# A change to a kernel

A Trainium2 kernel in raw Bass. Each change is traced through the code before it is run; then its result is given, and at the end why.

## The inputs

From the reference program:

~~~python
D_MODEL = 1024
BATCH = 1
SEQ = 256
DEPTH = 1
HEAD_DIM = 64
Q_BLOCK = 128
RMS_EPS = 1e-6
NEG_INF = -1e30
FORCE_SCORE = 1e9
N_BUCKETS = 32
BUCKET_EXACT = 16
BUCKET_MAX_DIST = 2048
A_HEADS = 4
A_CMP_LEN = 32
A_CMP_STRIDE = 16
A_PHI_HIDDEN = 128
A_SEL_BLOCK = 64
A_SEL_TOPK = 16
A_WINDOW = 512
B_GROUPS = ((128, 1), (512, 4), (2048, 16))
B_HEADS_PER_GROUP = 2
B_HEADS = B_HEADS_PER_GROUP * len(B_GROUPS)
C_HEADS = 4
D_HEADS = 4
D_Q_LORA = 256
D_KV_LORA = 128
D_NOPE = 64
D_ROPE = 32
D_VDIM = 64
ROPE_THETA = 10000.0
D_FF = 2816
FFN_CONV_WIDTH = 3
N_BRANCHES = 4
IN_SPLITS = (
    A_HEADS * HEAD_DIM,
    6 * HEAD_DIM,
    3 * A_HEADS,
    3 * B_HEADS * HEAD_DIM,
    3 * C_HEADS * HEAD_DIM,
    C_HEADS,
    D_Q_LORA,
    D_KV_LORA,
    D_ROPE,
)
D_IN = sum(IN_SPLITS)
A_OUT = A_HEADS * HEAD_DIM
B_OUT = B_HEADS_PER_GROUP * HEAD_DIM
C_OUT = C_HEADS * HEAD_DIM
D_OUT = D_HEADS * D_VDIM
DEPTH_2 = 2
CHUNK = 64
N_MEM = 256
EPS = 1e-6
IDX_HEADS = 8
def setup_inputs(seed=0):
    out = dict(first_inputs(seed))
    for name, value in second_inputs(seed + 1).items():
        if name != "x":
            out[name + "_2"] = value
    return out
def setup_inputs(seed=0):
    import zlib
    import numpy as np
    out = dict(_drawn_inputs(seed))
    spreads = {}
    factors = {'mla_q_norm': 3.219,
     'l0_ffn1_norm_2': 7.658,
     'l0_mix_norm_2': 3.895,
     'l0_a_q_norm_2': 8.0,
     'l0_a_k_norm_2': 8.0,
     'l0_idx_k_norm_2': 6.261,
     'l0_b_q_norm_2': 8.0,
     'l0_b_k_norm_2': 8.0,
     'l0_b_lq1_2': 8.0,
     'l0_b_lk1_2': 8.0,
     'l0_b_lq2_2': 21.416,
     'l0_b_subln_2': 8.0,
     'l0_mem_norm_2': 8.0,
     'l0_mem_src_norm_2': 8.0,
     'l0_mem_q_norm_2': 8.0,
     'l0_mem_k_norm_2': 8.0,
     'l0_ffn2_norm_2': 8.0,
     'l1_ffn1_norm_2': 8.0,
     'l1_mix_norm_2': 8.0,
     'l1_c_q_norm_2': 8.0,
     'l1_c_k_norm_2': 8.0,
     'l1_c_rel_bias_2': 4.272,
     'l1_mem_norm_2': 8.0,
     'l1_mem_src_norm_2': 8.0,
     'l1_mem_q_norm_2': 8.0,
     'l1_mem_k_norm_2': 8.0,
     'l1_ffn2_norm_2': 32.293,
     'l0_b_lk2_2': 8.0}
    for name, (base, spread) in spreads.items():
        noise = np.random.default_rng([zlib.crc32(name.encode()), seed]).standard_normal(out[name].shape)
        drawn = base * np.exp(spread * noise) if base else spread * noise
        out[name] = jnp.asarray(drawn.astype(out[name].dtype))
    for name, factor in factors.items():
        out[name] = (out[name] * factor).astype(out[name].dtype)
    return out
~~~

## The kernel

This version passes the check below. Parts that the changes do not touch are left out, as marked.

~~~python
import math
import numpy as np
import concourse.bass as bass
from concourse import mybir
F32 = mybir.dt.float32
F32R = mybir.dt.float32r
ACT = mybir.ActivationFunctionType
ALU = mybir.AluOpType
AX = mybir.AxisListType
P = 128
S = 256
NB = S // P
D = 1024
KT = D // P
DH = 64
FF = 2816
FT = FF // P
# ... lines 18 to 20 left out
HALF = 512
SLOT = 2048
RING = 4
# ... lines 24 to 46 left out
CONST = Columns(ident=P, upto=P, ones=P, causal=S, cmp_mask=30, cmp_valid=2, cos=2 * 16, sin=2 * 16)
TABLE = Columns(hot_rel=TOE, hot_t5=TOE, rel_mask=TOE)
PARAM = Columns(mla_q=2, mla_kv=1, a_q=1, a_k=1, idx_k=1, b_q=1, b_k=1, subln=1, c_q=1, c_k=1,
# ... lines 50 to 53 left out
def constants():
    c = np.zeros((P, CONST.n), np.float32)
    p = np.arange(P)
    CONST(c, "ident")[:] = np.eye(P)
# ... lines 58 to 84 left out
class Matrix:
    def __init__(self, first, count, width):
        self.first, self.count, self.width = first, count, width
        self.per = SLOT // width
        self.slots = -(-count // self.per)
    def slot(self, i):
        return self.first + i // self.per
    def offset(self, i):
        return i % self.per * self.width
# ... lines 94 to 102 left out
def first_in_columns():
# ... lines 104 to 115 left out
    rows = (h64(kv, 3) + h64(kv, 5) + list(range(640, 652)) + list(range(b + 768, b + 1152))
            + list(range(c + 512, c + 768)) + list(range(2572, 2576)) + list(range(2576, 2992)))
    return tiles, rows
# ... lines 119 to 122 left out
def stream_plan():
    plan = [("in_t", 15 * KT, P), ("in_n", 3 * KT, HALF), ("mla", 3, HALF), ("phi", 32, P)]
    for i in range(4):
        plan += [(f"branch{i}", 2 if i == 1 else 4, HALF), (f"gate{i}", 2 * KT, HALF)]
    plan += [("w_o", 2 * KT, HALF), ("up", FT * 2 * KT, P), ("down", 2 * FT, HALF)]
    for layer in range(2):
        plan += [(f"up1_{layer}", FT * 2 * KT, P), (f"down1_{layer}", 2 * FT, HALF)]
        if layer == 0:
            plan += [("even", 7 * KT, HALF), ("even_tail", KT, S), ("even_out", 2 * KT, HALF)]
        else:
            plan += [("odd", 6 * KT, HALF), ("odd_out", 2 * KT, HALF)]
        plan += [(f"wkv{layer}", 2 * KT, HALF), (f"wq{layer}", KT, HALF), (f"wo{layer}", 8, HALF)]
        plan += [(f"up2_{layer}", FT * 2 * KT, P), (f"down2_{layer}", 2 * FT, HALF)]
    out, first = {}, 0
    for name, count, width in plan:
        out[name] = Matrix(first, count, width)
        first += out[name].slots
    return out, first
def pack_stream(x):
    plan, slots = stream_plan()
    out = np.zeros((slots, P, SLOT), np.float32)
    def pairs(g, u):
        g, u = by_chunk(g, P), by_chunk(u, P)
        return [piece for f in range(FT) for piece in g[f * KT:(f + 1) * KT] + u[f * KT:(f + 1) * KT]]
    w_in = x["w_in"][0]
    tiles, rows = first_in_columns()
    pieces = {"in_t": by_chunk(w_in[:, tiles], P), "in_n": by_chunk(w_in[:, rows], HALF)}
    w1 = [x[n][0].reshape(32, DH, P) for n in ("nsa_phi_k_w1", "nsa_phi_v_w1")]
    pieces["phi"] = [np.concatenate([w[i] for w in w1], 0) for i in range(32)]
    pieces["mla"] = by_chunk(x["mla_w_uq"][0], HALF) + by_chunk(x["mla_w_ukv"][0], HALF)
    for i, n in enumerate("abcd"):
# ... lines 154 to 175 left out
    for name, m in plan.items():
        assert len(pieces[name]) == m.count, name
        for i, piece in enumerate(pieces[name]):
            at = m.offset(i)
            out[m.slot(i), :, at:at + piece.shape[1]] = piece
# ... lines 181 to 205 left out
def pack_rows(x):
    first = [x[n][0] for n in ("norm_attn_pre", "norm_ffn_pre", "norm_attn_post", "norm_ffn_post")]
    rest = [x[f"l{layer}_{n}_2"] for layer in range(2)
            for n in ("ffn1_norm", "mix_norm", "mem_src_norm", "mem_norm", "ffn2_norm")]
    return np.stack(first + rest)
# ... lines 211 to 213 left out
NAMES = ["squares_ready", "sums_ready", "means_ready", "roots_ready", "rows_scaled", "tiles_turned",
         "turned_by_act", "turned_by_dve", "highs_ready", "banks_filled", "drained_by_act", "drained_by_dve",
         "gates_ready", "hidden_ready", "convolved", "scores_ready", "logits_ready", "probs_ready",
         "probs_turned", "probs_copied", "out_ready", "out_taken", "inputs_ready", "partial_ready",
# ... lines 218 to 220 left out
        self.engine, self.sem, self.n = engine, sem, 0
    def __call__(self, instruction):
        self.n += 1
        instruction.then_inc(self.sem, 1)
        self.engine.wait_ge(self.sem, self.n)
class Core:
    def __init__(self, nc, stream):
# ... lines 228 to 233 stand in the diff
        raw_at = self.top
        self.raw = t("raw", [P, RING, SLOT])
        self.low = self.over("low", [P, RING, SLOT], F32R, raw_at)
        self.high = t("high", [P, RING, SLOT], F32R)
        self.h = t("h", [P, NB, D])
        self.xh = t("xh", [P, KT, S], F32R)
        self.xl = t("xl", [P, KT, S], F32R)
# ... lines 241 to 248 left out
        self.t = t("t", [P, 24, S])
        self.oh = self.over("oh", [P, KT, S], F32R, turned)
        self.ol = self.over("ol", [P, KT, S], F32R, turned + KT * S * 4)
        xn = self.xn_at = self.top
        self.xn = t("xn", [P, NB, D])
        self.latent_h = self.over("latent_h", [P, 3, S], F32R, xn)
        self.latent_l = self.over("latent_l", [P, 3, S], F32R, xn + 3 * S * 4)
        self.forget = self.over("forget", [P, NB, 4, S], F32, xn)
        self.taken = self.over("taken", [P, NB, S], F32, xn)
        work = self.top
        self.logit = t("logit", [P, 2, 2, S])
        self.prob = t("prob", [P, 2, 2, S])
        self.prob_t = t("prob_t", [P, 2, 4, P])
        self.square = self.over("square", [P, 3, D], F32, work)
        self.bias = t("bias", [P, 16, S])
        self.gain = t("gain", [P, D])
        self.gain2 = t("gain2", [P, D])
        self.const = t("const", [P, CONST.n])
        self.param = t("param", [P, PARAM.n])
        self.stat = t("stat", [P, 80])
        self.nmax = t("nmax", [P, 64])
        self.den = t("den", [P, 64])
        self.rden = t("rden", [P, 64])
        self.small = t("small", [P, 192])
        self.ident = CONST(self.const, "ident")
        self.products = self.u[:, 1, 2600:3368].rearrange("p (b g h d) -> p b g h d", b=NB, g=3, h=2)
        self.bank = [nc.alloc_psum_tensor(f"bank{i}", [P, HALF], F32) for i in range(8)]
        sem = nc.alloc_semaphore
        self.slot_loaded = [sem(f"slot_loaded{i}") for i in range(RING)]
        self.high_split, self.low_split, self.slot_used = sem("high_split"), sem("low_split"), sem("slot_used")
# ... lines 279 to 281 left out
        self.act_next = self.dve_next = 0
        self.loads = 0
    def tile(self, name, shape, dtype=F32):
        size = int(np.prod(shape[1:])) * 4
        out = self.nc.alloc_sbuf_tensor_at(name, shape, dtype, offset=self.top)
        self.top += -(-size // 64) * 64
        assert self.top <= self.limit, (name, self.top, self.limit)
        return out
    def over(self, name, shape, dtype, at):
        return self.nc.alloc_sbuf_tensor_at(name, shape, dtype, offset=at)
    def split_high(self, act, last):
        for n in range(self.act_next, min(last + LEAD, self.slots - 1) + 1):
            act.wait_ge(self.slot_loaded[n % RING], 16 * (n // RING + 1))
            act.activation(self.high[:, n % RING, :], self.raw[:, n % RING, :], ACT.Copy).then_inc(self.high_split, 1)
            self.act_next = n + 1
# ... lines 297 to 302 stand in the diff
    def piece(self, pe, m, i, width=None):
        if i % m.per == 0:
            pe.wait_ge(self.low_split, m.slot(i) + 1)
        at, r = m.offset(i), m.slot(i) % RING
        cut = slice(at, at + (width or m.width))
        return self.high[:, r, cut], self.low[:, r, cut]
    def release(self, instruction, m, i):
        if m.ends_slot(i):
# ... lines 311 to 313 left out
    def wait_output(self, engine, m, i, s, others):
        if m.ends_slot(i):
            engine.wait_ge(self.slot_used, m.slot(i) + 1)
        else:
            engine.wait_ge(s["banks_filled"], others)
def mm3(pe, out, left, right, start, stop):
    (lh, ll), (rh, rl) = left, right
    pe.matmul(out, lh, rh, start=start, stop=False)
    pe.matmul(out, lh, rl, start=False, stop=False)
    return pe.matmul(out, ll, rh, start=False, stop=stop)
def mm(pe, out, left, right, start, stop):
    return pe.matmul(out, left, right, start=start, stop=stop)
class Stage:
    def __init__(self, core):
        self.core = core
# ... lines 329 to 336 left out
class Setup(Stage):
# ... lines 338 to 341 left out
    def gpsimd(self, pool, s):
# ... lines 343 to 347 left out
        pool.dma_start(c.gain[:, :], self.dram["rows"][0:1, :].to_broadcast([P, D])).then_inc(c.loaded, 16)
# ... lines 349 to 354 left out
    def tensor(self, pe, s):
        c = self.core
        pe.wait_ge(c.loaded, 80)
        mm(pe, c.bank[0][0:10, 0:TOE], PARAM(c.param, "rel")[0:32], TABLE(self.table, "hot_rel")[0:32],
           True, True).then_inc(s["out_ready"], 1)
        mm(pe, c.bank[1][0:12, 0:TOE], PARAM(c.param, "t5")[0:32], TABLE(self.table, "hot_t5")[0:32],
# ... lines 361 to 373 left out
class Loads:
    def __init__(self, *pairs):
        self.pairs = pairs
    def start(self, core, pool):
        for dst, src in self.pairs:
            pool.dma_start(dst, src).then_inc(core.loaded, 16)
            core.loads += 1
    def finish(self, core, pool):
        pool.wait_ge(core.loaded, 16 * core.loads)
def spread(rows, wide):
    heads = rows.shape[0]
    return wide[0:heads], bass.AP(tensor=rows.tensor, offset=rows.offset, ap=[[TOE, heads], [0, P], [1, TOE]])
def toeplitz(wide, heads):
    return bass.AP(tensor=wide.tensor, offset=wide.offset + P - 1, ap=[[TOE - 1, P], [P * TOE, heads], [1, S]])
class Turn(Stage):
    def __init__(self, core, segments, groups, loads=None):
# ... lines 390 to 392 left out
        for src, *_ in segments:
            self.at.append(cols)
            cols += src.shape[1]
        self.cols = cols
        assert cols <= 80
        self.by = [("act", "dve") if g[3] == "pair" else (("act",) if i % 2 == 0 else ("dve",))
                   for i, g in enumerate(groups)]
    def drained(self, engine, g):
        return sum(engine in b for b in self.by[:g + 1])
    def gpsimd(self, pool, s):
        if self.loads:
            self.loads.start(self.core, pool)
            self.loads.finish(self.core, pool)
    def tensor(self, pe, s):
        c = self.core
        for g, (need, sources, width, kind, dst, gain) in enumerate(self.groups):
# ... lines 409 to 415 left out
            for j, src in enumerate(sources):
                last = pe.transpose(c.bank[g % 4][0:width, j * P:(j + 1) * P], src, self.core.ident)
            last.then_inc(s["tiles_turned"], 1)
    def scalar(self, act, s):
        c = self.core
        for i, (src, dst, gain, factor) in enumerate(self.segments):
            if i >= 3:
                act.wait_ge(s["sums_ready"], i - 2)
            h, w = src.shape[1], src.shape[2]
            sq = c.square[:, i % 3, 0:h * w].rearrange("p (h w) -> p h w", w=w)
            act.activation(sq, src, ACT.Square).then_inc(s["squares_ready"], 1)
# ... lines 427 to 429 left out
        for g, (need, sources, width, kind, dst, gain) in enumerate(self.groups):
            if "act" not in self.by[g]:
                continue
# ... lines 433 to 435 left out
            if gain is None:
                i = act.activation(out, ps, ACT.Copy)
            else:
                i = act.activation(out, ps, ACT.Copy, scale=gain)
            i.then_inc(s["turned_by_act"], 1)
    def vector(self, dve, s):
        c = self.core
        step = Steps(dve, s["dve_step"])
        for i, (src, dst, gain, factor) in enumerate(self.segments):
            h, w = src.shape[1], src.shape[2]
# ... lines 446 to 450 left out
        for i, (src, dst, gain, factor) in enumerate(self.segments):
            h, w = src.shape[1], src.shape[2]
# ... lines 453 to 456 left out
        if self.segments:
            dve.sem_inc(s["means_ready"], 1)
            dve.wait_ge(s["roots_ready"], 1)
            step(dve.reciprocal(c.stat[:, 0:self.cols], c.stat[:, 0:self.cols]))
        for i, (src, dst, gain, factor) in enumerate(self.segments):
            h, w = src.shape[1], src.shape[2]
            dst = src if dst is None else dst
            r = c.stat[:, self.at[i]:self.at[i] + h]
            if gain is not None:
                m = dve.scalar_tensor_tensor(dst[:, 0, :], src[:, 0, :], r, gain, ALU.mult, ALU.mult)
            elif h == 1:
                m = dve.tensor_scalar(dst[:, 0, :], src[:, 0, :], r, None, ALU.mult)
            else:
                m = dve.tensor_tensor(dst, src, r.unsqueeze(2).to_broadcast([P, h, w]), ALU.mult)
            m.then_inc(s["rows_scaled"], 1)
        for g, (need, sources, width, kind, dst, gain) in enumerate(self.groups):
            if "dve" not in self.by[g]:
                continue
            ps = c.bank[g % 4][0:width, 0:len(sources) * P].rearrange("p (n q) -> p n q", q=P)
            dve.wait_ge(s["tiles_turned"], g + 1)
            if kind == "pair":
                dve.wait_ge(s["turned_by_act"], self.drained("act", g))
                hi = dst[0].bitcast(F32)
                if gain is None:
# ... lines 481 to 483 left out
            elif gain is None:
# ... lines 485 to 488 left out
def norm_turn(core, src, gain, dst_h, dst_l, loads=None, norm=True):
    segments, groups = [], []
    for b in range(NB):
        rows = src[:, b:b + 1, :]
        if norm:
            segments.append((rows, core.xn[:, b:b + 1, :], gain, 1.0))
        rows = core.xn[:, b, :] if norm else src[:, b, :]
# ... lines 496 to 501 left out
    def __init__(self, core, name, tiles, loads=None):
        super().__init__(core)
        self.m, self.tiles, self.loads = core.plan[name], tiles, loads
        self.last = [(t + 1) * KT - 1 for t in range(tiles)]
# ... lines 506 to 534 left out
class Project(Stage):
    def __init__(self, core, x, jobs, loads=None):
# ... lines 537 to 544 left out
    def tensor(self, pe, s):
        c = self.core
        xh, xl = self.x
        for n, (m, i0, kts, width, dst) in enumerate(self.jobs):
# ... lines 549 to 563 left out
        for n, (m, i0, kts, width, dst) in enumerate(self.jobs):
# ... lines 565 to 569 left out
        for n, (m, i0, kts, width, dst) in enumerate(self.jobs):
# ... lines 571 to 573 left out
class Residual(Stage):
    def __init__(self, core, name, x, kts, factor=1.0, gain=None, loads=None):
        super().__init__(core)
        self.m, self.x, self.kts, self.factor, self.gain, self.loads = core.plan[name], x, kts, factor, gain, loads
    def gpsimd(self, pool, s):
        if self.loads:
            self.loads.start(self.core, pool)
            self.loads.finish(self.core, pool)
    def tensor(self, pe, s):
        c, m = self.core, self.m
        xh, xl = self.x
        for k in range(self.kts):
            self.input_wait(pe, s, k)
            for half in range(2):
                i = 2 * k + half
                w = c.piece(pe, m, i)
                for b in range(NB):
                    cut = slice(b * P, (b + 1) * P)
                    last = mm3(pe, c.bank[4 + 2 * b + half][:, :], (xh[:, k, cut], xl[:, k, cut]), w,
# ... lines 593 to 596 left out
    def scalar(self, act, s):
        c = self.core
        c.split_high(act, self.m.slot(self.m.count - 1))
        if self.gain is None:
            return
        act.wait_ge(c.slot_used, self.m.slot(self.m.count - 1) + 1)
# ... lines 603 to 608 left out
    def vector(self, dve, s):
        c = self.core
        c.split_low(dve, self.m.slot(self.m.count - 1))
        step = Steps(dve, s["dve_step"])
        dve.wait_ge(c.slot_used, self.m.slot(self.m.count - 1) + 1)
        if self.gain is not None:
# ... lines 615 to 621 left out
        for b in range(NB):
            for half in range(2):
                ps = c.bank[4 + 2 * b + half][:, :]
                cut = slice(half * HALF, (half + 1) * HALF)
                if self.gain is None:
# ... lines 627 to 631 left out
class Ffn(Residual):
    def __init__(self, core, up, down, factor=1.0, gain=None, conv=False, loads=None):
        super().__init__(core, down, (core.hh, core.hl), FT, factor, gain, loads)
        self.up, self.conv = core.plan[up], conv
    def tensor(self, pe, s):
        c = self.core
        for f in range(FT):
            if f >= 4:
                pe.wait_ge(s["hidden_ready"], f - 3)
            for part in range(2):
                for k in range(KT):
                    i = (2 * f + part) * KT + k
                    last = mm3(pe, c.bank[f % 4][:, part * S:(part + 1) * S], c.piece(pe, self.up, i),
                               (c.xh[:, k, :], c.xl[:, k, :]), k == 0, k == KT - 1)
# ... lines 646 to 649 left out
    def buffers(self, f):
        c = self.core
        gate, value = c.square[:, 0, (f % 2) * HALF:(f % 2) * HALF + S], c.square[:, 0, (f % 2) * HALF + S:(f % 2 + 1) * HALF]
        return gate, value, c.square[:, 1, (f % 2) * S:(f % 2 + 1) * S], c.square[:, 2, (f % 2) * S:(f % 2 + 1) * S]
    def scalar(self, act, s):
        c = self.core
        w = PARAM(c.param, "conv_w").rearrange("p (j f) -> p j f", j=3)
        bias = PARAM(c.param, "conv_b")
        for f in range(FT):
            c.split_high(act, self.up.first + f)
            ps = c.bank[f % 4]
            gate, value, silu, product = self.buffers(f)
            act.wait_ge(c.slot_used, self.up.first + f + 1)
            if f >= 2:
                act.wait_ge(s["gates_ready"], f - 1)
            if self.conv:
                act.activation(gate, ps[:, 0:S], ACT.Identity, bias=bias[:, f:f + 1], scale=w[:, 2, f:f + 1])
                act.activation(value, ps[:, S:HALF], ACT.Identity, bias=bias[:, FT + f:FT + f + 1],
                               scale=w[:, 2, FT + f:FT + f + 1]).then_inc(s["partial_ready"], 1)
# ... lines 669 to 675 left out
    def vector(self, dve, s):
# ... lines 677 to 679 left out
        for f in range(FT):
            c.split_low(dve, self.up.first + f)
            ps = c.bank[f % 4]
            gate, value, silu, product = self.buffers(f)
            if self.conv:
                dve.wait_ge(s["partial_ready"], f + 1)
                for j in (1, 0):
                    back = 2 - j
                    for part, buf, col in ((0, gate, f), (1, value, FT + f)):
                        i = dve.scalar_tensor_tensor(buf[:, back:S], ps[:, part * S:(part + 1) * S - back],
                                                     w[:, j, col:col + 1], buf[:, back:S], ALU.mult, ALU.add)
                        if j == 1 or part == 0:
# ... lines 692 to 698 left out
            dve.tensor_tensor(product, silu, value if self.conv else ps[:, S:HALF], ALU.mult)\
# ... lines 700 to 704 left out
class Merge(Stage):
    TILES = ((0, 1), (2,), (3, 4), (5, 6))
    def tensor(self, pe, s):
        c = self.core
        for n in range(4):
            branch, gate = c.plan[f"branch{n}"], c.plan[f"gate{n}"]
# ... lines 711 to 713 left out
            for half in range(2):
                for j, k in enumerate(kts):
                    i = half * len(kts) + j
                    w = c.piece(pe, branch, i)
                    for b in range(NB):
                        cut = slice(b * P, (b + 1) * P)
                        last = mm3(pe, c.bank[4 + 2 * half + b][:, :], (c.oh[:, k, cut], c.ol[:, k, cut]), w,
                                   j == 0, j == len(kts) - 1)
                    c.release(last, branch, i)
            for half in range(2):
                for k in range(KT):
                    i = half * KT + k
                    w = c.piece(pe, gate, i)
                    for b in range(NB):
                        cut = slice(b * P, (b + 1) * P)
                        last = mm3(pe, c.bank[2 * half + b][:, :], (c.xh[:, k, cut], c.xl[:, k, cut]), w,
                                   k == 0, k == KT - 1)
                    c.release(last, gate, i)
    def scalar(self, act, s):
        c = self.core
        for n in range(4):
            gate = c.plan[f"gate{n}"]
            for half in range(2):
                c.split_high(act, gate.first + 2 * half + 1)
                act.wait_ge(c.slot_used, gate.first + 2 * half + 2)
# ... lines 739 to 744 left out
    def vector(self, dve, s):
        c = self.core
        step = Steps(dve, s["dve_step"])
        for n in range(4):
            gate = c.plan[f"gate{n}"]
            for half in range(2):
                c.split_low(dve, gate.first + 2 * half + 1)
# ... lines 752 to 762 left out
class Unit:
    def __init__(self, q, k, v, parts, scale, dv, finish, cols, bias=None, minus=False, extra=None):
        self.q, self.k, self.v, self.parts, self.scale, self.dv = q, k, v, parts, scale, dv
        self.finish, self.cols, self.bias, self.minus, self.extra = finish, cols, bias, minus, extra
        self.n, self.nk = len(q), sum(parts)
class Attention(Stage):
    def __init__(self, core, units, before=None, loads=None):
        super().__init__(core)
        self.units, self.before, self.loads = units, before, loads
    def gpsimd(self, pool, s):
        if self.loads:
            self.loads.start(self.core, pool)
            self.loads.finish(self.core, pool)
    def scores(self, i):
        u = self.units[i]
        return self.core.bank[i % 2][:, :].rearrange("p (n k) -> p n k", n=2)[:, 0:u.n, 0:u.nk]
    def tensor(self, pe, s):
        c, units = self.core, self.units
        def score(i):
            u = units[i]
            if i >= 2:
                pe.wait_ge(s["logits_ready" if units[i - 2].bias is not None else "probs_ready"], i - 1)
            ps = self.scores(i)
            for j in range(u.n):
                last = mm(pe, ps[:, j, :], u.q[j], u.k[j], True, True)
            last.then_inc(s["scores_ready"], 1)
        score(0)
        score(1)
        for i, u in enumerate(units):
            pe.wait_ge(s["probs_ready"], i + 1)
            if i >= 2:
                pe.wait_ge(s["probs_copied"], i - 1)
            for j in range(u.n):
                for t, size in enumerate(u.parts):
                    at = (j * len(u.parts) + t) * P
                    last = pe.transpose(c.bank[2 + i % 2][0:size, at:at + P],
                                        c.prob[:, i % 2, j, t * P:t * P + size], c.ident)
            last.then_inc(s["probs_turned"], 1)
            if i + 2 < len(units):
                score(i + 2)
            pe.wait_ge(s["probs_copied"], i + 1)
            if i >= 2:
                pe.wait_ge(s["out_taken"], i - 1)
            for j in range(u.n):
                for t, size in enumerate(u.parts):
                    last = mm(pe, c.bank[4 + i % 2][:, j * u.dv:(j + 1) * u.dv],
                              c.prob_t[0:size, i % 2, j * len(u.parts) + t, :], u.v[j][t],
                              t == 0, t == len(u.parts) - 1)
            last.then_inc(s["out_ready"], 1)
    def scalar(self, act, s):
        c, units = self.core, self.units
        c.split_high(act, -LEAD)
        def exp(i):
            u = units[i]
            act.wait_ge(s["logits_ready"], i + 1)
            if i >= 2:
                act.wait_ge(s["probs_turned"], i - 1)
            for j in range(u.n):
                src, scale = (c.logit[:, i % 2, j, 0:u.nk], 1.0) if u.bias is not None else (self.scores(i)[:, j, :], u.scale)
                col = u.cols.start + j * (u.cols.step or 1)
                last = act.activation(c.prob[:, i % 2, j, 0:u.nk], src, ACT.Exp, bias=c.nmax[:, col:col + 1],
                                      scale=scale, accum_out=c.den[:, col:col + 1])
            last.then_inc(s["probs_ready"], 1)
        exp(0)
        for i, u in enumerate(units):
            if i + 1 < len(units):
                exp(i + 1)
            act.wait_ge(s["probs_turned"], i + 1)
            if i >= 2:
                act.wait_ge(s["out_ready"], i - 1)
            size, tiles = u.parts[0], u.n * len(u.parts)
            act.activation(c.prob_t[0:size, i % 2, 0:tiles, :],
                           c.bank[2 + i % 2][0:size, 0:tiles * P].rearrange("p (n q) -> p n q", q=P),
                           ACT.Copy).then_inc(s["probs_copied"], 1)
    def vector(self, dve, s):
        c, units = self.core, self.units
        step = Steps(dve, s["dve_step"])
        def logits(i):
            u = units[i]
            dve.wait_ge(s["scores_ready"], i + 1)
            if i >= 2:
                dve.wait_ge(s["probs_ready"], i - 1)
            ps = self.scores(i)
            if u.bias is None:
                step(dve.tensor_reduce(c.nmax[:, u.cols], ps, AX.X, ALU.max, negate=True))
                dve.tensor_scalar(c.nmax[:, u.cols], c.nmax[:, u.cols], u.scale, None, ALU.mult)\
                   .then_inc(s["logits_ready"], 1)
                return
            t = c.logit[:, i % 2, 0:u.n, 0:u.nk]
            step(dve.scalar_tensor_tensor(t, ps, u.scale, u.bias, ALU.mult, ALU.subtract if u.minus else ALU.add))
            if u.extra is not None:
                step(dve.tensor_tensor(t, t, u.extra, ALU.add))
            dve.tensor_reduce(c.nmax[:, u.cols], t, AX.X, ALU.max, negate=True).then_inc(s["logits_ready"], 1)
        logits(0)
        for i, u in enumerate(units):
            if i + 1 < len(units):
                logits(i + 1)
            dve.wait_ge(s["out_ready"], i + 1)
            if i:
                dve.wait_ge(s["out_taken"], i)
            ps = c.bank[4 + i % 2][:, 0:u.n * u.dv].rearrange("p (n d) -> p n d", n=u.n)
            u.finish(dve, step, u, ps).then_inc(s["out_taken"], 1)
def scaled(core, dst, factor=None, add=False):
    def finish(dve, step, u, ps):
        r = core.rden[:, u.cols]
        step(dve.reciprocal(r, core.den[:, u.cols]))
        if factor is not None:
            step(dve.tensor_tensor(r, r, factor, ALU.mult))
        if not add:
            return dve.tensor_tensor(dst, ps, r.unsqueeze(2).to_broadcast([P, u.n, u.dv]), ALU.mult)
        for j in range(u.n):
            col = u.cols.start + j * (u.cols.step or 1)
            last = dve.scalar_tensor_tensor(dst[:, j, :], ps[:, j, :], core.rden[:, col:col + 1], dst[:, j, :],
                                            ALU.mult, ALU.add)
        return last
    return finish
def kept(core, dst):
    return lambda dve, step, u, ps: dve.tensor_copy(dst, ps)
class Compress(Stage):
    def __init__(self, core):
        super().__init__(core)
        c = core
        self.m = c.plan["phi"]
        free = c.u[:, 0, 2600:3720]
        self.x = free[:, 0:512].rearrange("p (l c) -> p l c", c=16)
        self.xh = c.over("blocks_h", [P, 32, 16], F32R, c.xn_at)
        self.xl = c.over("blocks_l", [P, 32, 16], F32R, c.xn_at + 512 * 4)
# ... lines 890 to 892 left out
        self.lf = free[:, 560:568].rearrange("p (b h) -> p b h", b=NB)
        self.t1 = free[:, 576:584].rearrange("p (b h) -> p b h", b=NB)
        self.t2 = free[:, 592:600].rearrange("p (b h) -> p b h", b=NB)
        self.cq = free[:, 608:616].rearrange("p (b h) -> p b h", b=NB)
        self.spread = c.square[:, 0, :].rearrange("p (b h q) -> p b h q", b=NB, h=4)
        self.gates = core.small[:, 96:96 + 24].rearrange("p (b g) -> p b g", b=NB)
        self.cmp_gates = core.small[:, 128:136].rearrange("p (b h) -> p b h", b=NB)
    def tensor(self, pe, s):
# ... lines 901 to 909 stand in the diff
        upto, ones = CONST(c.const, "upto"), CONST(c.const, "ones")
        mm(pe, c.bank[2][:, 0:4], upto, self.lf[:, 0, :], True, True)
        mm(pe, c.bank[2][:, 4:8], ones, self.lf[:, 0, :], True, False)
        mm(pe, c.bank[2][:, 4:8], upto, self.lf[:, 1, :], False, True).then_inc(s["scores_ready"], 1)
        for h in range(4):
            ps = c.bank[3 + h // 2][:, (h % 2) * S:(h % 2 + 1) * S]
            mm(pe, ps[:, 0:P], self.spread[:, 0, h, :], upto, True, True)
            mm(pe, ps[:, P:S], self.spread[:, 0, h, :], ones, True, False)
            last = mm(pe, ps[:, P:S], self.spread[:, 1, h, :], upto, False, True)
        last.then_inc(s["scores_ready"], 1)
        pe.wait_ge(s["gates_ready"], 1)
        mm(pe, c.bank[5][:, 0:16], PARAM(c.param, "w2k"), self.g[:, 0, :], True, True)
        mm(pe, c.bank[6][0:16, 0:DH], self.g[:, 1, :], PARAM(c.param, "w2v"), True, True).then_inc(s["out_ready"], 1)
    def scalar(self, act, s):
        c = self.core
        act.wait_ge(s["convolved"], 1)
        act.activation(self.xh[:, :, :], self.x, ACT.Copy).then_inc(s["highs_ready"], 1)
        c.split_high(act, self.m.first + self.m.slots - 1)
# ... lines 928 to 930 left out
        step(act.activation(self.t2, self.t2, ACT.Exp, scale=-1.0))
        act.activation(self.t2, self.t2, ACT.Ln, bias=1.0).then_inc(s["means_ready"], 1)
# ... lines 933 to 935 left out
        act.wait_ge(c.slot_used, self.m.first + self.m.slots)
        act.activation(self.g[:, 0, :], c.bank[0][:, 0:16], ACT.Gelu_apprx_tanh)
        act.activation(self.g[:, 1, :], c.bank[1][:, 0:16], ACT.Gelu_apprx_tanh).then_inc(s["gates_ready"], 1)
    def vector(self, dve, s):
# ... lines 940 to 944 left out
        for part in range(2):
            cut = slice(16 * part, 16 * part + 16)
            last = dve.tensor_tensor(self.x[:, cut, 0:15], tok[:, :, part:part + 15],
# ... lines 948 to 950 left out
        dve.tensor_tensor(self.xl[:, :, :], self.x, self.xh[:, :, :].bitcast(F32), ALU.subtract)\
           .then_inc(s["inputs_ready"], 1)
        bias = PARAM(c.param, "f_bias")
        for b in range(NB):
            last = dve.tensor_tensor(self.t1[:, b, :], c.u[:, b, 780:784], bias, ALU.add)
        last.then_inc(s["sums_ready"], 1)
        c.split_low(dve, self.m.first + self.m.slots - 1)
# ... lines 958 to 969 left out
        for b in range(NB):
            nk = (b + 1) * P
            for h in range(4):
                ps = c.bank[3 + h // 2][:, (h % 2) * S:(h % 2) * S + nk]
                dve.scalar_tensor_tensor(c.forget[:, b, h, 0:nk], ps, self.cq[:, b, h:h + 1], causal[:, S - nk:S],
# ... lines 975 to 1004 left out
class Dilated(Stage):
    def __init__(self, core, kept_products, base):
# ... lines 1007 to 1010 left out
        self.nm, self.den = shape(c.nmax[:, cut]), shape(c.den[:, cut])
# ... lines 1012 to 1016 left out
    def scalar(self, act, s):
        act.wait_ge(s["inputs_ready"], 1)
        for b in range(NB):
            last = act.activation(self.e[:, b], self.e[:, b], ACT.Exp)
        last.then_inc(s["probs_ready"], 1)
    def vector(self, dve, s):
# ... lines 1023 to 1029 left out
        dve.wait_ge(s["probs_ready"], 1)
# ... lines 1031 to 1048 left out
class Select(Stage):
    def __init__(self, core, q, k, weights):
# ... lines 1051 to 1054 left out
        self.score = c.square[:, 1, 0:HALF].rearrange("p (b k) -> p b k", b=NB)
        self.best = c.square[:, 1, HALF:HALF + 16].rearrange("p (b k) -> p b k", b=NB)
        self.w = c.square[:, 2, 0:16].rearrange("p (b h) -> p b h", b=NB)
        self.units = [(b, pair) for b in range(NB) for pair in ((0, 2), (1, 3), (4, 6), (5, 7))]
    def tensor(self, pe, s):
        c = self.core
        for i, (b, pair) in enumerate(self.units):
            nk = (b + 1) * P
            if i >= 2:
                pe.wait_ge(s["probs_ready"], i - 1)
            for j, h in enumerate(pair):
                last = mm(pe, c.bank[i % 2][:, j * S:j * S + nk], self.q(h)[:, b * P:(b + 1) * P],
                          self.k(h)[:, 0:nk], True, True)
            last.then_inc(s["scores_ready"], 1)
    def scalar(self, act, s):
        c = self.core
        for i, (b, pair) in enumerate(self.units):
            nk = (b + 1) * P
# ... lines 1073 to 1075 left out
            ps = c.bank[i % 2][:, :].rearrange("p (j k) -> p j k", j=2)[:, :, 0:nk]
            act.activation(self.relu[:, i % 2, :, 0:nk], ps, ACT.Relu, scale=DH ** -0.5)\
               .then_inc(s["probs_ready"], 1)
    def vector(self, dve, s):
# ... lines 1080 to 1083 left out
        for i, (b, pair) in enumerate(self.units):
            nk = (b + 1) * P
            dve.wait_ge(s["probs_ready"], i + 1)
            for j, h in enumerate(pair):
                r, score, w = self.relu[:, i % 2, j, 0:nk], self.score[:, b, 0:nk], self.w[:, b, h:h + 1]
                if i % 4 == 0 and j == 0:
                    step(dve.tensor_scalar(score, r, w, None, ALU.mult))
                else:
                    m = dve.scalar_tensor_tensor(score, r, w, score, ALU.mult, ALU.add)
# ... lines 1093 to 1096 left out
        for b in range(NB):
            nk = (b + 1) * P
            score = self.score[:, b, 0:nk]
            step(dve.memset(score[0:DH, nk - DH:nk], NEG))
# ... lines 1101 to 1104 left out
class Lambda(Stage):
    def vector(self, dve, s):
# ... lines 1107 to 1113 left out
        dve.wait_ge(s["probs_ready"], 1)
# ... lines 1115 to 1118 left out
    def scalar(self, act, s):
        c = self.core
        act.wait_ge(s["sums_ready"], 1)
        act.activation(c.small[:, 146:148], c.small[:, 144:146], ACT.Exp).then_inc(s["probs_ready"], 1)
# ... lines 1123 to 1138 left out
def first_units(c, compress):
    units = []
    rel = c.bias
    pairs = ((0, 2), (1, 3))
    for b in range(NB):
        nk, parts = (b + 1) * P, [P] * (b + 1)
        keys, qs = slice(0, nk), block_cut(b)
        for pair in pairs:
            q = [half(c.t, h, qs) for h in pair]
            rows = slice((pair[0] % 2) * DH, (pair[0] % 2 + 1) * DH)
# ... lines 1149 to 1162 left out
    for b in range(NB):
        nk, parts = (b + 1) * P, [P] * (b + 1)
# ... lines 1165 to 1175 left out
    for b in range(NB):
        nk, parts = (b + 1) * P, [P] * (b + 1)
# ... lines 1178 to 1198 left out
def memory_stages(c, layer, dram, next_gain):
# ... lines 1200 to 1210 left out
    for b in range(NB):
        for n, at in enumerate((0, D)):
            rows = u[:, b, at:at + HALF]
# ... lines 1214 to 1216 left out
    units = []
# ... lines 1218 to 1240 left out
def first_mixer(c, dram):
# ... lines 1242 to 1251 left out
    for b in range(NB):
        q, kv = u[:, b, 784:1040], u[:, b, 1040:1168]
        segments += [(q.unsqueeze(1), None, None, 1.0), (kv.unsqueeze(1), None, None, 1.0)]
        for tile, rows, g in ((0, q[:, 0:P], "mla_q"), (1, q[:, P:2 * P], "mla_q"), (2, kv, "mla_kv")):
            col = PARAM(c.param, g)[:, tile % 2:tile % 2 + 1]
# ... lines 1257 to 1271 left out
    units, base = first_units(c, compress)
# ... lines 1273 to 1276 left out
def even_mixer(c, dram):
# ... lines 1278 to 1283 left out
    for b in range(NB):
# ... lines 1285 to 1287 left out
        for at, tiles, t0, gain, need in ((0, 4, 0, "a_q", 1), (512, 4, 4, "a_k", 1), (1024, 4, 8, None, 1),
                                          (3584, 1, 12, "idx_k", 2), (1536, 4, 13, "b_q", 3), (2048, 4, 17, "b_k", 3)):
            col = PARAM(c.param, gain) if gain else None
# ... lines 1291 to 1294 left out
    units = []
    for b in range(NB):
        nk, parts = (b + 1) * P, [P] * (b + 1)
# ... lines 1298 to 1305 left out
        for pair in ((0, 1), (2, 3)):
            for part in range(2):
                at, heads = 2 * len(units), slice(pair[0], pair[0] + 2)
                rows = slice(part * DH, (part + 1) * DH)
# ... lines 1310 to 1318 left out
def odd_mixer(c, dram):
# ... lines 1320 to 1323 left out
    for b in range(NB):
        for n, gain in enumerate(("c_q", "c_k")):
            rows = u[:, b, n * D:(n + 1) * D]
# ... lines 1327 to 1329 left out
    units = []
    for b in range(NB):
        nk, parts = (b + 1) * P, [P] * (b + 1)
# ... lines 1333 to 1362 left out
        after = [(g2, row("l1_ffn1")), (c.bias[:, 0:16, :], toeplitz(dram["band_wide"], 16))] if layer == 0 else []
# ... lines 1364 to 1368 left out
def program(nc, dram, out):
    core = Core(nc, dram["stream"])
# ... lines 1371 to 1374 left out
    def meet(engine, n):
        engine.drain().then_inc(core.stage_done, 1)
        engine.wait_ge(core.stage_done, 4 * (n + 1))
        engine.nop(nofuse=True)
    with nc.Block() as block:
# ... lines 1380 to 1403 left out
        def _(sp):
            for n in range(core.act_next):
                if n >= RING:
                    sp.wait_ge(core.slot_used, n - RING + 1)
                sp.dma_start(core.raw[:, n % RING, :], core.stream[n]).then_inc(core.slot_loaded[n % RING], 16)
# ... lines 1409 to 1427 left out
~~~

## The check

Each version is built for the chip and then run in the instruction-level simulator with its race detector on. The run must end, and the outputs must be finite and agree with the reference within bounds. A version can fail by a data race, a semaphore race, a deadlock, NaN or inf, wrong values, a read of memory that it has not written, or a refusal by the build. The simulator fills memory that was never written with NaN and refuses most reads of bytes that still belong to an earlier tile.

## Change 1, to the kernel above

~~~diff
--- before.py
+++ after.py
@@ -228,6 +228,8 @@
         self.nc = nc
         self.plan, self.slots = stream_plan()
         self.stream = stream
+        phi = self.plan["phi"]
+        self.unsplit = range(phi.first, phi.first + phi.slots)
         self.top = -(-nc.sbuf_base // 64) * 64
         self.limit = nc.sbuf_usable_end
         t = self.tile
@@ -256,8 +258,7 @@
         self.forget = self.over("forget", [P, NB, 4, S], F32, xn)
         self.taken = self.over("taken", [P, NB, S], F32, xn)
         work = self.top
-        self.logit = t("logit", [P, 2, 2, S])
-        self.prob = t("prob", [P, 2, 2, S])
+        self.prob = t("prob", [P, 4, 2, S])
         self.prob_t = t("prob_t", [P, 2, 4, P])
         self.square = self.over("square", [P, 3, D], F32, work)
         self.bias = t("bias", [P, 16, S])
@@ -297,6 +298,10 @@
     def split_low(self, dve, last):
         for n in range(self.dve_next, min(last + LEAD, self.slots - 1) + 1):
             dve.wait_ge(self.high_split, n + 1)
+            if n in self.unsplit:
+                dve.drain().then_inc(self.low_split, 1)
+                self.dve_next = n + 1
+                continue
             dve.tensor_tensor(self.low[:, n % RING, :], self.raw[:, n % RING, :],
                               self.high[:, n % RING, :].bitcast(F32), ALU.subtract).then_inc(self.low_split, 1)
             self.dve_next = n + 1
@@ -773,22 +778,23 @@
         if self.loads:
             self.loads.start(self.core, pool)
             self.loads.finish(self.core, pool)
+    SCORE_BANKS = (0, 1, 6)
     def scores(self, i):
         u = self.units[i]
-        return self.core.bank[i % 2][:, :].rearrange("p (n k) -> p n k", n=2)[:, 0:u.n, 0:u.nk]
+        bank = self.core.bank[self.SCORE_BANKS[i % 3]]
+        return bank[:, :].rearrange("p (n k) -> p n k", n=2)[:, 0:u.n, 0:u.nk]
     def tensor(self, pe, s):
         c, units = self.core, self.units
         def score(i):
             u = units[i]
-            if i >= 2:
-                pe.wait_ge(s["logits_ready" if units[i - 2].bias is not None else "probs_ready"], i - 1)
+            if i >= 3:
+                pe.wait_ge(s["logits_ready" if units[i - 3].bias is not None else "probs_ready"], i - 2)
             ps = self.scores(i)
             for j in range(u.n):
                 last = mm(pe, ps[:, j, :], u.q[j], u.k[j], True, True)
             last.then_inc(s["scores_ready"], 1)
-        score(0)
-        score(1)
-        for i, u in enumerate(units):
+        def turn(i):
+            u = units[i]
             pe.wait_ge(s["probs_ready"], i + 1)
             if i >= 2:
                 pe.wait_ge(s["probs_copied"], i - 1)
@@ -796,10 +802,10 @@
                 for t, size in enumerate(u.parts):
                     at = (j * len(u.parts) + t) * P
                     last = pe.transpose(c.bank[2 + i % 2][0:size, at:at + P],
-                                        c.prob[:, i % 2, j, t * P:t * P + size], c.ident)
+                                        c.prob[:, i % 4, j, t * P:t * P + size], c.ident)
             last.then_inc(s["probs_turned"], 1)
-            if i + 2 < len(units):
-                score(i + 2)
+        def value(i):
+            u = units[i]
             pe.wait_ge(s["probs_copied"], i + 1)
             if i >= 2:
                 pe.wait_ge(s["out_taken"], i - 1)
@@ -809,18 +815,28 @@
                               c.prob_t[0:size, i % 2, j * len(u.parts) + t, :], u.v[j][t],
                               t == 0, t == len(u.parts) - 1)
             last.then_inc(s["out_ready"], 1)
+        for i in range(min(3, len(units))):
+            score(i)
+        for i in range(len(units) + 1):
+            if i < len(units):
+                turn(i)
+            if i + 3 < len(units):
+                score(i + 3)
+            if i:
+                value(i - 1)
     def scalar(self, act, s):
         c, units = self.core, self.units
         c.split_high(act, -LEAD)
         def exp(i):
             u = units[i]
             act.wait_ge(s["logits_ready"], i + 1)
-            if i >= 2:
-                act.wait_ge(s["probs_turned"], i - 1)
+            if i >= 4:
+                act.wait_ge(s["probs_turned"], i - 3)
             for j in range(u.n):
-                src, scale = (c.logit[:, i % 2, j, 0:u.nk], 1.0) if u.bias is not None else (self.scores(i)[:, j, :], u.scale)
+                dst = c.prob[:, i % 4, j, 0:u.nk]
+                src, scale = (dst, 1.0) if u.bias is not None else (self.scores(i)[:, j, :], u.scale)
                 col = u.cols.start + j * (u.cols.step or 1)
-                last = act.activation(c.prob[:, i % 2, j, 0:u.nk], src, ACT.Exp, bias=c.nmax[:, col:col + 1],
+                last = act.activation(dst, src, ACT.Exp, bias=c.nmax[:, col:col + 1],
                                       scale=scale, accum_out=c.den[:, col:col + 1])
             last.then_inc(s["probs_ready"], 1)
         exp(0)
@@ -840,28 +856,33 @@
         def logits(i):
             u = units[i]
             dve.wait_ge(s["scores_ready"], i + 1)
-            if i >= 2:
-                dve.wait_ge(s["probs_ready"], i - 1)
+            if i >= 4:
+                dve.wait_ge(s["probs_turned"], i - 3)
             ps = self.scores(i)
             if u.bias is None:
                 step(dve.tensor_reduce(c.nmax[:, u.cols], ps, AX.X, ALU.max, negate=True))
                 dve.tensor_scalar(c.nmax[:, u.cols], c.nmax[:, u.cols], u.scale, None, ALU.mult)\
                    .then_inc(s["logits_ready"], 1)
                 return
-            t = c.logit[:, i % 2, 0:u.n, 0:u.nk]
+            t = c.prob[:, i % 4, 0:u.n, 0:u.nk]
             step(dve.scalar_tensor_tensor(t, ps, u.scale, u.bias, ALU.mult, ALU.subtract if u.minus else ALU.add))
             if u.extra is not None:
                 step(dve.tensor_tensor(t, t, u.extra, ALU.add))
             dve.tensor_reduce(c.nmax[:, u.cols], t, AX.X, ALU.max, negate=True).then_inc(s["logits_ready"], 1)
-        logits(0)
-        for i, u in enumerate(units):
-            if i + 1 < len(units):
-                logits(i + 1)
+        def finish(i):
+            u = units[i]
             dve.wait_ge(s["out_ready"], i + 1)
             if i:
                 dve.wait_ge(s["out_taken"], i)
             ps = c.bank[4 + i % 2][:, 0:u.n * u.dv].rearrange("p (n d) -> p n d", n=u.n)
             u.finish(dve, step, u, ps).then_inc(s["out_taken"], 1)
+        logits(0)
+        logits(1)
+        for i in range(len(units) + 2):
+            if i + 2 < len(units):
+                logits(i + 2)
+            if i >= 2:
+                finish(i - 2)
 def scaled(core, dst, factor=None, add=False):
     def finish(dve, step, u, ps):
         r = core.rden[:, u.cols]
@@ -901,9 +922,10 @@
         c = self.core
         pe.wait_ge(s["inputs_ready"], 1)
         for l in range(32):
-            wh, wl = c.piece(pe, self.m, l)
+            c.piece(pe, self.m, l)
+            w = c.raw[:, self.m.slot(l) % RING, self.m.offset(l):self.m.offset(l) + P]
             for part, rows in ((0, slice(0, DH)), (1, slice(DH, P))):
-                last = mm3(pe, c.bank[part][:, 0:16], (wh[rows], wl[rows]), (self.xh[rows, l, :], self.xl[rows, l, :]),
+                last = mm(pe, c.bank[part][:, 0:16], w[rows], self.x[rows, l, :],
                            l == 0, l == 31)
             c.release(last, self.m, l)
         pe.wait_ge(s["partial_ready"], 1)
~~~

### Trace

1. Hunks in order.
 - `Core.__init__`: `self.unsplit`, a range of the phi slots.
 - `logit` goes; `prob` becomes `[P, 4, 2, S]`.
 - `split_low`: phi slots get a drain that increments `low_split` instead of the subtraction.
 - `Attention`: score banks 0, 1, 6; PE body split into `score`, `turn`, `value`; `exp` and `logits` use `prob[i % 4]`, with the wait of `logits` moved to `probs_turned`; DVE runs `logits` two loop steps ahead and `finish` two behind.
 - `Compress.tensor`: one fp32 `mm` from `raw` and `self.x` replaces `mm3`.

2. Space and overlay. Before: logit 2·2·256 = 1024 floats, prob 1024, prob_t 2·4·128 = 1024, total 3072. After: prob 4·2·256 = 2048 plus 1024, again 3072. `square` is `[P, 3, D]` = 3072 floats at `work`, so it still ends where `bias` begins. No address after it moves. Whether a left-out line still names `c.logit` cannot be told; every printed use is replaced.

3. Does `raw` still hold the phi weights when PE reads them? `low` is laid over `raw` at `raw_at`, so the subtraction would destroy them. The phi plan is 32 pieces of width 128, `per` = 2048/128 = 16, hence 2 slots, both inside `unsplit`. The branch tests `n` itself, so a slot reached early by LEAD in an earlier stage is skipped too. The weights survive.

4. Is that read ordered after the load? The DMA increments `slot_loaded`; ACT waits for it and increments `high_split`; DVE waits `high_split >= n + 1` and its drain increments `low_split`; PE, in `c.piece`, waits `low_split >= slot + 1` at l = 0 and l = 16. The chain is complete, and ACT's read of `raw` has also ended by then. The drain increments by 1 after DVE goes idle, so counts from earlier subtractions cannot be overtaken. The form `drain().then_inc` is also in `meet`.

5. When is the slot reloaded? `c.release(last, ...)` follows both parts of piece l, and SP waits `slot_used >= n - RING + 1`. MATMULs complete in program order according to the Trainium skill's TensorE page, so the part-1 matmul finishing covers part 0. The reload cannot overtake a phi read.

6. Is `self.x` complete? It was formerly the source for `xh` and `xl`. ACT copies all of it after `convolved`, and the `xl` subtraction, which reads both x and `xh`, increments `inputs_ready`, for which PE waits. The printed later fields (`lf` from column 560, `t1`, `t2`, `cq`) lie beyond x's 512 columns. The declarations at lines 890 to 892 are not printed. Nothing shown writes x during the matmuls.

7. Operand legality: stationary `w[rows]` is `[64, 128]` fp32, moving `x[rows, l, :]` is `[64, 16]` fp32, both starting at partition 0 or at 64. Output is 128 by 16 in bank 0 or 1. The row tiles 0 and 64 go to different banks, so the row-tile collision rule is not met. `start` only at l = 0 and `stop` at l = 31 give one group per bank. fp32 products need no correction terms, so accuracy does not fall.

8. Score banks. First trips: score(0), score(1), score(2) fill 0, 1, 6. score(3) returns to bank 0 and waits for count i − 2 = 1, i.e. unit 0's logits (biased) or exp (unbiased, where ACT also reads the bank). Moreover turn(0) before it waits `probs_ready >= 1`. Middle: score(7) to bank 1 waits count 5, unit 4, the former tenant. Banks 2 to 5 serve transposes and outputs, and no printed attention line touches 6. Other stages using bank 6 are separated by `meet`.

9. The `prob` ring. logits(4) writes slot 0 after `probs_turned >= 1`, so turn(0) has read it; PE had waited for exp(0), so ACT's write is ordered as well. An unbiased unit leaves the write to `exp(i)`, which has the same wait, i − 3. In place, `exp` reads and writes the same elements. Before it, `step` waits for the bias add and any `extra` add, and the reduce that follows increments `logits_ready`. Both `t` and `nmax` are therefore finished.

10. The removed DVE wait, `probs_ready >= i - 1`, guarded logit reuse and incidentally `nmax`. If columns were reused within three units, `nmax` could be overwritten early. The printed even mixer uses `at = 2 * len(units)`, distinct; the other column choices are left out. Nothing printed shows such reuse.

11. Remaining buffers. turn(i) waits copy(i−2) before bank 2 + i % 2. copy(i) waits `out_ready >= i - 1`, value(i−2), before `prob_t[i % 2]`. value(i) waits `out_taken >= i - 1`, finish(i−2), before bank 4 + i % 2. Every two-deep ring retains its guard.

12. Can the new order deadlock? PE: turn(k+1), score(k+4), value(k). ACT: exp(k+1), copy(k). DVE: logits(k+4), finish(k).
 - logits(4) needs score(4), issued after value(0)'s predecessor steps: turn(1) needs exp(1), which needs logits(1), already issued.
 - score(4) needs logits(1) or exp(1). value(0) then needs copy(0), which needs turn(0) and follows exp(1). finish(0) follows.
 - Middle: score(9), in trip 6, follows value(4), which needs finish(2). DVE issues finish(2) after logits(6) and before logits(9). logits(6) needs score(6), from PE trip 3. copy(5) needs turn(5) and value(3), both before value(5).
 - Last: PE trip n performs only value(n−1); DVE trips n and n+1 perform finish(n−2) and finish(n−1). No circle arises. Starting `logits(1)` needs two units; the old code likewise called score(1).

13. Does `finish` moving later lose a dependency? `scaled(add=True)` reads its destination, and `dve.wait_ge(s["out_taken"], i)` holds finish(i) behind finish(i−1). `den` is ordered by exp, turn, value and `out_ready`. If some bias or extra were produced by an earlier finish, the longer lead would matter; the unit builders are mostly left out, and no printed one does so.

14. Weighing: no printed line gives a fault. The riskiest new access is PE reading `raw` directly under an aliased `low`; it is closed by `if n in self.unsplit:` together with the `low_split` wait in `piece`. Next is the four-deep `prob` ring, closed by `dve.wait_ge(s["probs_turned"], i - 3)`. Residual doubt lies in left-out users of `prob`, `logit` and column slices. The forecast is that the version should pass.

Verdict before the run: it passes the check (chance of passing: 87 in 100).

### Result

The version passed the check.

## Why change 1 passed

A near version failed with a semaphore race:

~~~text
SemaphoreRace: DVE (I-13414) increments semaphore 105:low_split from 15 to 16 and is not ordered after PE (I-601)'s wait for it >= 13, which can be met by DVE (I-13406) (incremented it to 13) and also by this update: on hardware the wait may pass after either.
~~~

From that version to this one (the hunks that bear on the fault; 8 others are left out):

~~~diff
--- before.py
+++ after.py
@@ -301,5 +300,5 @@
             dve.wait_ge(self.high_split, n + 1)
             if n in self.unsplit:
-                dve.sem_inc(self.low_split, 1)
+                dve.drain().then_inc(self.low_split, 1)
                 self.dve_next = n + 1
                 continue
~~~

The place most likely to break is the count of `low_split` for the phi slots. `split_low` no longer runs a subtraction there, yet PE still waits in `piece` with `pe.wait_ge(self.low_split, m.slot(i) + 1)`. The line that keeps it right is `dve.drain().then_inc(self.low_split, 1)`.

The near version had `dve.sem_inc(self.low_split, 1)` in that place. Its message: DVE I-13414 raises `low_split` from 15 to 16, unordered after PE's wait for `>= 13`, which I-13406 meets by raising it to 13 and which the later update can also meet. The message does not name the opcodes, but the plan's slot counts do: `in_t` takes slots 0 to 7, `in_n` 8 to 13, `mla` 14 and `phi` 15 and 16. The step from 15 to 16 is therefore the bare increment of the first phi slot, and the step to 13 is the subtraction of slot 12, in `in_n`. The PSUM page states the rule: a sequencer-only instruction waits only for earlier ones to be dispatched, so its increment can fire before an engine instruction completes; a standalone increment belongs on a drain, which waits until the engine is idle. With the drain, the phi count cannot come before the earlier subtractions' counts.

The eight other hunks between the two versions are not printed; the listing marks them as not bearing on the fault. The phi weights survive because `if n in self.unsplit:` skips the write through `low`, which lies over `raw`.

The trace in hindsight. The forecast was right. Step 4 decided it: "The drain increments by 1 after DVE goes idle, so counts from earlier subtractions cannot be overtaken", the very point on which the near version failed. Step 14 ranked the aliased `raw` read first and named the `low_split` wait, but not the drain as its closing line.

Step 9 holds: both `exp` and `logits` wait for `probs_turned` at `i - 3`.

Steps 2, 6, 10 and 13 rested partly on left-out lines: other users of `logit`, the fields of `Compress`, column slices, and unit builders. The pass settles those doubts for the simulator, not for a chip.

To carry over. When a change replaces an engine instruction that carried a semaphore increment with a standalone one, check that the increment is ordered, by a drain for instance, after each wait that it could meet or after the increments which that wait counted; a sequencer-only instruction with neither order can run ahead of earlier work whose increments go to the same semaphore.
